# A change to a kernel

A Trainium2 kernel in raw Bass. Each change is traced through the code before it is run; then its result is given, and at the end why.

## The inputs

From the reference program:

~~~python
D_MODEL = 1024
BATCH = 1
SEQ = 512
DEPTH = 1
CHUNK = 64
Q_BLOCK = 128
HEAD_DIM = 64
H_FOX = 8
H_CHK = 8
W_FOX = H_FOX * HEAD_DIM
W_CHK = H_CHK * HEAD_DIM
LEFT_CHUNKS = 8
MAX_REL = 128
N_REL = 2 * MAX_REL + 1
N_BRANCH = 2
D_FF = 4 * D_MODEL
EPS = 1e-6
NEG = -1e30
N_IN = 3 * W_FOX + H_FOX + 3 * W_CHK + N_BRANCH * D_MODEL
SPLITS = tuple(np.cumsum([W_FOX, W_FOX, W_FOX, H_FOX, W_CHK, W_CHK, W_CHK]).tolist())
DEPTH_2 = 2
N_EVEN = (DEPTH_2 + 1) // 2
N_ODD = DEPTH_2 // 2
DN_ALPHA = (2.0 * DEPTH_2) ** 0.25
DN_BETA = (8.0 * DEPTH_2) ** -0.25
LN_EPS = 1e-5
RMS_EPS = 1e-6
GLA_HEADS = 4
GLA_DK = 64
GLA_DV = 128
GLA_GATE_RANK = 16
GLA_TAU = 16.0
GLA_QK = GLA_HEADS * GLA_DK
GLA_V = GLA_HEADS * GLA_DV
GLA_SPLITS = (GLA_QK, GLA_QK, GLA_V, GLA_V, GLA_GATE_RANK)
GLA_IN = sum(GLA_SPLITS)
GLA_OFFSETS = tuple(int(o) for o in np.cumsum(GLA_SPLITS)[:-1])
RW_HEADS = 8
RW_N = 64
RW_W = RW_HEADS * RW_N
RW_DECAY_RANK = 64
RW_A_RANK = 64
RW_GATE_RANK = 160
def setup_inputs(seed=0):
    out = dict(first_inputs(seed))
    for name, value in second_inputs(seed + 1).items():
        if name != "x":
            out[name + "_2"] = value
    return out
def setup_inputs(seed=0):
    import zlib
    import numpy as np
    out = dict(_drawn_inputs(seed))
    spreads = {}
    factors = {'norm1': 7.732,
     'norm2': 3.188,
     'gla_gate_b_2': 7.721,
     'gla_norm_g_2': 8.0,
     'rwkv_w2_2': 2.979,
     'rwkv_a0_2': 8.0,
     'rwkv_k_k_2': 8.0,
     'rwkv_k_a_2': 8.0,
     'rwkv_r_k_2': 3.261,
     'rwkv_ln_g_2': 8.0,
     'rwkv_ln_b_2': 8.0,
     'mla_q_norm_g_2': 8.0,
     'mla_w_q_b_2': 3.131,
     'mla_kv_norm_g_2': 8.0}
    for name, (base, spread) in spreads.items():
        noise = np.random.default_rng([zlib.crc32(name.encode()), seed]).standard_normal(out[name].shape)
        drawn = base * np.exp(spread * noise) if base else spread * noise
        out[name] = __import__('jax').numpy.asarray(drawn.astype(out[name].dtype))
    for name, factor in factors.items():
        out[name] = (out[name] * factor).astype(out[name].dtype)
    return out
~~~

## The kernel

This version passes the check below. Parts that the changes do not touch are left out, as marked.

~~~python
import math
from contextlib import ExitStack
import numpy as np
import concourse.bass as bass
from concourse import mybir
F32 = mybir.dt.float32
F32R = mybir.dt.float32r
BF16 = mybir.dt.bfloat16
I32 = mybir.dt.int32
ACT = mybir.ActivationFunctionType
ALU = mybir.AluOpType
AX = mybir.AxisListType
P = 128
T = 512
D = 1024
KD = D // P
NT = T // P
# ... lines 18 to 26 left out
MAX_REL = 128
# ... lines 28 to 30 left out
    def at(self, n):
        return self.sem, n + self.base
class Chain:
    def __init__(self, eng, signal, before=0):
        self.eng, self.counter, self.before, self.n = eng, signal, before, 0
# ... lines 36 to 41 left out
        self.nc, self.ctx, self.counters, self.stage_no, self.named = nc, ctx, {}, 0, 0
    def sb(self, ctx, name, shape, dtype=F32, side="left"):
        return ctx.enter_context(self.nc.sbuf_tensor(f"{name}_{self.stage_no}", shape, dtype, side=side))
    def alias(self, name, shape, dtype, at):
        return self.nc.alloc_sbuf_tensor_at(f"{name}_{self.stage_no}", shape, dtype, offset=at)
# ... lines 47 to 68 left out
    nc, ctx = core.nc, core.ctx
    core.x = core.sb(ctx, "x", [P, KD, T])
    core.ident = core.sb(ctx, "ident", [P, P])
    core.ident16 = core.sb(ctx, "ident16", [P, P], BF16)
    core.ones = core.sb(ctx, "ones", [P, 32])
    core.mean_ones = core.sb(ctx, "mean_ones", [P, P])
    core.head_ones = core.sb(ctx, "head_ones", [P, P])
    core.centre = core.sb(ctx, "centre", [P, P])
    core.head_ident = core.sb(ctx, "head_ident", [P, HD])
    core.causal_mask = core.sb(ctx, "causal_mask", [P, P], BF16)
    core.chunk_mask = core.sb(ctx, "chunk_mask", [P, P], BF16)
    core.tri = core.sb(ctx, "tri", [P, 3, P])
    core.in_chunk = core.sb(ctx, "in_chunk", [P, CPT, HD])
    core.scan_keep = core.sb(ctx, "scan_keep", [P, T])
    core.pick_pair_head = core.sb(ctx, "pick_pair_head", [P, 4, P])
    core.of_own_half = core.sb(ctx, "of_own_half", [P, 2, HD])
# ... lines 85 to 95 left out
    places, at = [], 0
# ... lines 97 to 102 left out
    core.places, core.row_tiles = places, -(-at // P)
    core.vec = core.sb(ctx, "vec", [P, core.row_tiles * P])
    core.v = {name: core.vec[:, at:at + n] for name, _, at, n in places}
# ... lines 106 to 111 left out
        part = core.head_ones[HD * h:HD * h + HD, HD * h:HD * h + HD]
# ... lines 113 to 143 left out
    core.AH = core.sb(ctx, "act_hi", [P, KD, T], F32R)
    core.AL = core.sb(ctx, "act_lo", [P, KD, T], F32R)
class Span:
    def __init__(self, signal, n):
        self.sem, self.before = signal.sem, signal.base
        signal.base += n
    def at(self, n):
        return self.sem, n + self.before
# ... lines 152 to 156 left out
        self.weights, self.g, self.n, self.load = weights, g, n, load
# ... lines 158 to 164 left out
        super().__init__(weights, g, n, pair.loads[which in "cd"])
        self.pair, self.which = pair, which
    def raw_there(self):
        w, i = self.weights, self.pair.i
        first, second = (w.landed_at(load) for load in self.pair.loads)
# ... lines 170 to 177 left out
        self.weights, self.i, self.loads = weights, i, loads
    def blocks(self):
        return [self.weights.halves_of(load, self.seven) for load in self.loads]
class Weights:
    LOADS = 3
    def __init__(self, core, ctx):
        self.parts, self.loads, self.pairs = [], [], 0
# ... lines 185 to 187 left out
        self.hi, self.lo, self.used = core.sig("w_hi_ready"), core.sig("w_lo_ready"), core.sig("w_used")
# ... lines 189 to 195 left out
        load.before, self.users[room] = self.users.get(room), load
# ... lines 197 to 201 left out
        part = Part(self, len(self.parts), kt * tiles * width, load)
# ... lines 203 to 205 left out
    def add_pair(self, kt, first, second):
        rooms = self.pairs % 2, self.LOADS - self.pairs % 2
        pair = Pair(self, self.pairs, [self.add_load(kt, pieces, P, room) for pieces, room in zip((first, second), rooms)])
        pair.loads[1].pair = pair
        self.pairs += 1
        pair.parts = [PairPart(self, len(self.parts) + n, T if which == "d" else 2 * T, pair, which)
                      for n, which in enumerate("abcd")]
        self.parts += pair.parts
        pair.loads[0].freed = [self.sums.at(4 * pair.i + 4), self.lo.at(pair.parts[0].g + 1)]
        pair.loads[1].freed = [self.lo.at(pair.parts[3].g + 1)]
# ... lines 216 to 224 left out
    def load(self, e, n):
# ... lines 226 to 229 left out
        if load.chunks == 2:
# ... lines 231 to 233 left out
            for half, dst in enumerate(load.pair.seven.extra):
                e.dma_start(dst.rearrange("p (k n) -> p k n", n=P), src[:, kt // 2 * half:kt // 2 * (half + 1), :])                 .then_inc(self.landed[load.room].sem, 16)
            return
        for k0, kt, at, width, src in load.pieces:
# ... lines 238 to 249 left out
class Job:
    def __init__(self, weights, name, tiles, kt, pieces, group=1):
        self.name, self.tiles, self.kt, self.group = name, tiles, kt, group
        self.parts = [weights.add(kt, min(group, tiles - u), pieces(u)) for u in range(0, tiles, group)]
    def bind(self, operand, ready, epilogue):
        self.operand, self.ready, self.epilogue = operand, ready, epilogue
    def part(self, u):
        return self.parts[u // self.group]
# ... lines 258 to 262 left out
    def factors(self, g, s, k):
        (w_hi, w_lo), at = g.split_of(self.part(s.u)), (s.u % self.group * self.kt + k) * P
        hi, lo = (x[:, s.cols] for x in self.operand(s, k))
        return (w_hi[:, at:at + P], hi), (w_hi[:, at:at + P], lo), (w_lo[:, at:at + P], hi)
class SevenJob(Job):
    def __init__(self, weights, name, tiles, kt, pieces):
        self.name, self.tiles, self.kt, self.group = name, tiles, kt, 1
        self.pairs = [weights.add_pair(kt, pieces(u), pieces(u + 1)) for u in range(0, tiles, 2)]
        self.parts = [part for pair in self.pairs for part in pair.parts]
    def bind_seven(self, seven):
        self.seven = seven
        for pair in self.pairs:
# ... lines 275 to 279 left out
class TokenJob(Job):
    def __init__(self, weights, name, kt, pieces, together=1):
        self.name, self.tiles, self.kt, self.group, self.together = name, NT, kt, NT, together
        self.parts = [weights.add(2, 1, pieces(k), T) for k in range(0, kt, 2)]
    def starts(self, u, k):
        return self.parts[k // 2] if u == 0 and k % 2 == 0 else None
    def ends(self, u, k):
        return self.parts[k // 2] if u == NT - 1 and k % 2 else None
    def factors(self, g, s, k):
        w_hi, w_lo = (w[:, k % 2 * T:k % 2 * T + T] for w in g.split_of(self.parts[k // 2]))
        hi, lo = (x[:, s.u * P:(s.u + 1) * P] for x in self.operand(s, k))
        return (hi, w_hi), (lo, w_hi), (hi, w_lo)
# ... lines 292 to 299 left out
        self.job, self.u, self.cols, self.group = job, u, cols, group
        self.pair = job.pairs[u // 2] if isinstance(job, SevenJob) else None
        self.starts = [job.starts(u, k) if cols.start == 0 else None for k in range(job.kt)]
        self.ends = [job.ends(u, k) if cols.stop == T else None for k in range(job.kt)]
# ... lines 304 to 312 stand in the diff
        self.w_hi = [core.sb(ctx, f"w_hi{r}", [P, KD * P], F32R) for r in range(self.SLOTS)]
        self.w_lo = [core.sb(ctx, f"w_lo{r}", [P, KD * P], F32R) for r in range(self.SLOTS)]
        self.first, self.end = jobs[0].parts[0].g, jobs[-1].parts[-1].g + 1
        self.subs = []
        tiles = [(j, u) for j in jobs for u in range(j.tiles)]
        starts = {j.name: next(n for n, tile in enumerate(tiles) if tile[0] is j) for j in jobs}
        starts["end"] = len(tiles)
        self.edges = {}
        n = 0
        while n < len(tiles):
            behind = next((name for name in norms if starts[name] == n + EDGE), None)
            ahead = next((name for name in norms if starts[name] == n), None)
            if behind or ahead:
                self.edges[behind or ahead, "tail" if behind else "head"] = len(self.subs)
                for h in range(2):
                    for i in range(EDGE):
                        group = 1 if behind else (EDGE, 2)[h] if i == 0 else 0 if i < (EDGE, 2)[h] else 1
                        self.subs.append(Sub(*tiles[n + i], HALVES[h], group))
                n += EDGE
            else:
                j, u = tiles[n]
                together = j.together if isinstance(j, TokenJob) else 2 if isinstance(j, SevenJob) or (j, u) == (pair, 0) else 1
                for i in range(together):
                    self.subs.append(Sub(j, u + i, WHOLE, 0 if i else together))
                n += together
        self.bank = bank or [core.ps(ctx, f"acc{r}", [P, T]) for r in range(self.BANKS)]
        few, before = False, {}
        partial, made, made_act, acts, dves, found = 0, 0, 0, 0, 0, {}
        for n, s in enumerate(self.subs):
            few = (few or s.job is few_banks) and not (s.job is pair and s.u == 2)
# ... lines 343 to 346 left out
            elif s.group:
                four = [4 * (s.pair.i % 2) + i for i in range(4)]
                s.banks, s.befores = [self.bank[b] for b in four], [before.get(b) for b in four]
                for i, b in enumerate(four):
                    before[b] = (lambda s=s, i=i: s.job.seven.emptied(s.pair.i, i)) if i < 2 else                         (lambda s=s: s.job.epilogue.emptied(self, self.subs[s.n + 1]))
# ... lines 352 to 355 left out
            for k, part in enumerate(s.ends):
# ... lines 357 to 360 left out
            if s.pair and s.group:
                s.last = n + 2 == len(self.subs) or self.subs[n + 2].pair is None
                s.carried = self.subs[n - 1].pair.parts[2:] if self.subs[n - 1].pair else []
                for k, part in enumerate(s.pair.parts):
# ... lines 365 to 376 left out
    def start_of(self, job):
        return next(s.n for s in self.subs if s.job is job)
    def last_sub(self, job, u):
        return [s for s in self.subs if s.job is job and s.u == u][-1]
    def sub_of(self, job, u, half):
        return next(s for s in self.subs if s.job is job and s.u == u and s.cols in (WHOLE, HALVES[half]))
# ... lines 383 to 386 left out
    def dve_through(self, e, n):
        if n >= 0 and self.subs[n].dves:
            e.wait_ge(*self.dve.at(self.subs[n].dves))
    def finished(self, s):
        if s.pair:
# ... lines 392 to 397 stand in the diff
        return [p for p, old in self.replaced() if old.ended_by == n and old.ended_in is None]
    def freed_at_once(self, n):
        return [] if n in self.late else self.freed_by(n)
    def freed_late(self, n):
        return self.freed_by(n - 1) if n - 1 in self.late else []
    def freed_in(self, n):
        return [p for p, old in self.replaced() if old.ended_in == n]
    def replaced(self):
        parts = self.weights.parts
        return [(p, parts[p.g - self.SLOTS]) for p in parts[self.first + max(self.SLOTS, self.given):self.end]]
    def next_of(self, part):
        g = part.g + self.SLOTS
        return [self.weights.parts[g]] if self.first + self.given <= g < self.end else []
    def first_parts(self):
        return self.weights.parts[self.first + self.given:min(self.first + self.SLOTS, self.end)]
    def split_high(self, e, part):
# ... lines 414 to 420 stand in the diff
        last.then_inc(w.hi.sem, 1)
    def split_low(self, e, part):
        w = self.weights
        e.wait_ge(*w.hi.at(part.g + 1))
        w_hi, w_lo = self.split_of(part)
        for at, src in part.sources():
            last = e.tensor_tensor(w_lo[:, at], src, w_hi[:, at].bitcast(F32), ALU.subtract)
        last.then_inc(w.lo.sem, 1)
    def multiply(self, e, group, between):
        w = self.weights
        kt = group[0].job.kt
        for k in range(kt):
            between(group[0].n + len(group) * k / kt, group[0].n + len(group) * (k + 1) / kt)
            for s in group:
# ... lines 435 to 444 left out
                if s.ends[k]:
                    last.then_inc(w.used.sem, 1)
                elif k == kt - 1:
                    last.then_inc(self.partial.sem, 1)
    def run(self, *hooks):
        w = self.weights
        block = self.ctx.enter_context(self.core.nc.Block())
        @block.sync
        def _(e):
            for hook in hooks:
                hook.sync_first(e)
            w.loads_before(e, w.parts[self.end - 1].load.n + 1 + w.LOADS)
# ... lines 457 to 465 left out
        def _(e):
# ... lines 467 to 469 left out
            for s in self.subs:
                if s.pair and s.group:
                    s.job.seven.multiply(e, s, between)
                elif s.group:
                    self.multiply(e, self.subs[s.n:s.n + s.group], between)
            between(len(self.subs), len(self.subs) + 99)
        @block.scalar
        def _(e):
            for part in self.first_parts()[:self.early]:
                self.split_high(e, part)
            for hook in hooks:
                hook.scalar_after(e, -1)
            for part in self.first_parts()[self.early:]:
                self.split_high(e, part)
            for s in self.subs:
                for n in range(s.n, s.n + s.group):
                    for hook in hooks:
                        hook.scalar(e, n, n + 0.5)
                    for part in self.freed_late(n):
                        self.split_high(e, part)
                    for hook in hooks:
                        hook.scalar(e, n + 0.5, n + 1)
                    for part in self.freed_in(n):
# ... lines 493 to 498 stand in the diff
                for hook in hooks:
                    hook.scalar_after(e, s.n)
            for hook in hooks:
                hook.scalar(e, len(self.subs), len(self.subs) + 99)
        @block.vector
        def _(e):
            for part in self.first_parts()[:self.early]:
                self.split_low(e, part)
            for hook in hooks:
                hook.vector_after(e, -1)
            for part in self.first_parts()[self.early:]:
                self.split_low(e, part)
            for s in self.subs:
                for n in range(s.n, s.n + s.group):
                    for hook in hooks:
                        hook.vector(e, n, n + 0.5)
                    for part in self.freed_late(n):
                        self.split_low(e, part)
                    for hook in hooks:
                        hook.vector(e, n + 0.5, n + 1)
                    for part in self.freed_in(n):
# ... lines 520 to 525 stand in the diff
                for hook in hooks:
                    hook.vector_after(e, s.n)
            for hook in hooks:
                hook.vector(e, len(self.subs), len(self.subs) + 99)
# ... lines 530 to 550 left out
class SevenProducts(Hook):
    def __init__(self, core, g, jobs, norm, high_at, low_at, sums_at, made_at, extra, extra_free, splits, free=None,
                 high_free=None):
        self.core, self.g, self.w, self.norm, self.splits, self.free = core, g, core.weights, norm, splits, free
        self.high_free = high_free
        self.subs = [s for s in g.subs if s.job in jobs and s.group]
        name = core.name_of_next
        self.hi, self.lo = (core.alias(name(f"t_{s}"), [P, 4, 4, T // 2], F32R, at) for s, at in
                            (("hi", high_at), ("lo", low_at)))
# ... lines 560 to 570 left out
        self.first_extra = next(load for s in self.subs for load in s.pair.loads if load.room == self.w.LOADS)
        for s in self.subs:
            s.acc = self.z[:, 0:2, :].rearrange("p h q -> p (h q)")
            g.subs[s.n + 1].halves = [bank[:, 0:T // 2] for bank in (s.banks[3], s.banks[2])]
    def gpsimd(self, e):
        core, half, w = self.core, T // 2, self.w
        if self.free:
            e.wait_ge(*self.free)
# ... lines 579 to 596 left out
        before = None
        s2, s1, s3, s4 = (self.S[:, n * T:(n + 1) * T] for n in range(4))
        for s in self.subs:
            pair, i = s.pair, s.pair.i
            (a11, a12), (a21, a22) = pair.blocks()
            if before:
                e.wait_ge(*w.sums.at(4 * i))
                e.wait_ge(*w.lo.at(before.parts[1].g + 1))
# ... lines 605 to 611 left out
            if before:
                e.wait_ge(*w.lo.at(before.parts[2].g + 1))
# ... lines 614 to 619 left out
    def multiply(self, e, s, between):
        w, g, i, half = self.w, self.g, s.pair.i, T // 2
        a, b, c, d = s.pair.parts
        (p1, p3), (p2, p6), (p5, p7), (p4, _) = (self.halves(bank) for bank in s.banks)
        first, second = slice(0, half), slice(half, T)
# ... lines 625 to 650 left out
        product(p2, a, 1, plain(1, first)).then_inc(w.used.sem, 1)
# ... lines 652 to 654 left out
        product(p5, b, 1, sums(0)).then_inc(w.used.sem, 1)
# ... lines 656 to 658 left out
        product(p3, c, 1, plain(1, second)).then_inc(w.used.sem, 1)
        e.wait_ge(*w.lo.at(d.g + 1))
        room(3)
        product(p4, d, 0, sums(3)).then_inc(w.used.sem, 1)
# ... lines 663 to 674 left out
    def scalar_after(self, e, n):
        for k, after in enumerate(self.splits):
            if n == after:
# ... lines 678 to 680 left out
                e.activation(self.hi[:, k, :, :], self.t[:, k, :, :], ACT.Copy).then_inc(self.t_hi.sem, 1)
    def vector_pair(self, e, s):
# ... lines 683 to 704 left out
        e.wait_ge(*w.used.at(c.g + 1))
# ... lines 706 to 709 left out
        e.wait_ge(*w.used.at(d.g + 1))
        e.tensor_tensor(p4, p4, z[:, 4, :], ALU.add).then_inc(w.added.sem, 1)
    def before_of(self, s):
        at = self.subs.index(s)
        return [self.subs[at - 1]] if at else []
    def vector_after(self, e, n):
        for k, after in enumerate(self.splits):
# ... lines 717 to 747 left out
    def __init__(self, dst, share, shift, first=0):
# ... lines 749 to 777 left out
    def __init__(self, core, alpha=1.0, x_ready=always):
# ... lines 779 to 855 left out
        first, second, y = self.gates[:, i, :], self.gates[:, i + KD, :], self.y[:, i % 2, :]
# ... lines 857 to 866 left out
        e.tensor_tensor(first, first, y, ALU.add).then_inc(g.made.sem, 1)
        e.wait_ge(*g.act_of(s))
        e.tensor_tensor(self.low(i), first, self.high(i).bitcast(F32), ALU.subtract).then_inc(g.dve.sem, 1)
class Lead(Hook):
# ... lines 871 to 876 stand in the diff
                e.activation(self.high(k), self.src(k), ACT.Copy).then_inc(self.hi.sem, 1)
    def vector_after(self, e, n):
# ... lines 879 to 884 stand in the diff
        e.wait_ge(*self.lo.at(k + 1))
class Through(Hook):
    def __init__(self, core, tile, func, after):
        self.tile, self.func, self.after = tile, func, after
        self.done = Span(core.sig("through"), len(after))
    def scalar_after(self, e, n):
        for k, after in enumerate(self.after):
            if after == n:
                e.activation(self.tile(k), self.tile(k), self.func).then_inc(self.done.sem, 1)
    def wait(self, e):
        e.wait_ge(*self.done.at(len(self.after)))
class Square:
    def __init__(self, k, cols, h, after, before):
        self.k, self.cols, self.h, self.after, self.before = k, cols, h, after, before
class Norm(Hook):
    RING, LATE_SQUARES = T * 4, False
    def __init__(self, core, src, n, squares, high=None, low=None, in_place=True, g=None, b=None, eps=0.0, features=D,
                 spans=HALVES, level=(-1, -1), root=(0, 0), scale=(-1, -1), ready=None, readers=(), lane=0, free=None, free_bank=None):
        self.core, self.src, self.n, self.high, self.low, self.in_place = core, src, n, high, low, in_place
        self.g, self.b, self.eps, self.features, self.spans, self.ready = g, b, eps, features, spans, ready
        self.squares, self.level_after, self.root_before = squares, level, root
        self.scale_after = [[(after, 0, n)] if isinstance(after, int) else after for after in scale]
        self.readers, self.lane, self.free, self.free_bank = readers, lane, free, free_bank
# ... lines 908 to 917 left out
        self.hi, self.lo = Span(core.sig("norm_hi"), split * H * n), Span(core.sig("norm_lo"), split * H * (n - odd))
        self.lo_pool = Span(core.sig("norm_lo_pool"), split * H * odd)
        place = 0
        for i, q in enumerate(squares):
# ... lines 922 to 938 left out
        bank, at = (self.core.stat_bank[h], T // 2) if self.H == 2 else (self.core.stat_bank[1], 0)
# ... lines 940 to 951 left out
    def take_sum(self, e, q):
        e.wait_ge(*self.squared.at(q.n + 1))
        if q.n == 0 and self.free:
# ... lines 955 to 979 left out
    def wait(self, e, s, k):
        for h, reader in enumerate(self.readers):
# ... lines 982 to 985 left out
        sums, level, at = self.sums_of(h), self.stat_of(h, 0), h * self.quarter
# ... lines 987 to 1002 left out
    def part_low(self, e, h, k, lo):
        e.wait_ge(*self.hi.at(h * self.n + k + 1))
# ... lines 1005 to 1023 left out
    def scalar_after(self, e, n):
        for h in range(self.H):
            for q in self.squares:
                if q.after == n and (q.h == h if self.LATE_SQUARES else h == 0):
# ... lines 1028 to 1032 left out
                    elif self.free:
                        e.wait_ge(*self.free)
# ... lines 1035 to 1043 left out
    def part_high(self, e, h, k):
        e.wait_ge(*self.scaled.at(h * self.n + k + 1))
        e.activation(self.high(k)[:, self.spans[h]], self.out(h, k), ACT.Copy).then_inc(self.hi.sem, 1)
# ... lines 1047 to 1050 left out
class LayerNorm(Norm):
    LATE_SQUARES = True
    def __init__(self, core, mean=(0, 0), centre=(-1, -1), **kinds):
# ... lines 1054 to 1059 left out
    def gpsimd(self, e):
# ... lines 1061 to 1073 left out
        if self.high is not None:
            for h in range(2):
                for n, k in enumerate((1, 3, 5, 7, 0, 2, 4, 6)):
                    x = self.src(k)[:, HALVES[h]]
                    e.wait_ge(*(self.hi if k % 2 else self.lo).at(h * self.n + k + 1 if k % 2 else h * EDGE + k // 2 + 1))
# ... lines 1079 to 1082 left out
    def part_high(self, e, h, k):
# ... lines 1084 to 1087 left out
        else:
            e.activation(self.high(k)[:, HALVES[h]], x, ACT.Identity, bias=self.b[:, k:k + 1]).then_inc(self.hi.sem, 1)
    def part_low(self, e, h, k, lo):
        if lo is self.lo_pool:
            return super().part_low(e, h, k, lo)
        e.wait_ge(*self.hi.at(h * self.n + k + 1))
# ... lines 1094 to 1120 left out
def norm_space(core, ctx, layer_norms=True, at=None, bank=None):
# ... lines 1122 to 1127 left out
    core.norm_squares = buffer("norm_squares", [P, Norm.RING])
    core.norm_stat = buffer("norm_stat", [P, 2, 3, P])
    if layer_norms:
        core.norm_total = buffer("norm_total", [P, T])
    else:
        core.norm_y = buffer("norm_y", [P, 4, T // 2])
    core.stat_bank = bank or [core.ps(ctx, f"norm_bank{n}", [P, T]) for n in range(2)]
def tile_of(x, at=0):
    return lambda k: x[:, at + k, :]
def operand_of(high, low, at=0):
# ... lines 1138 to 1149 left out
    for h, first in enumerate((tail, tail + EDGE)):
# ... lines 1151 to 1158 left out
    return LayerNorm(core, squares=squares, mean=(a + 1.5, head + 0.5), centre=(a, b), level=(a + 1, b),
                     root=(a + 4.25, head + 3.25), scale=([(b - 1, 0, 4), (b, 4, KD)], b), **kinds)
WINDOW = 2 * P
class Start(Hook):
    EARLY, LATE = (0, 1), (2, 3)
    def __init__(self, core, ctx, A, x_tok_at, scratch_at, bank):
        self.core, self.source, self.bank = core, A["x"][0].rearrange("(t p) d -> t p d", p=P), bank
# ... lines 1166 to 1181 left out
        self.normed, self.hi, self.lo = (Span(core.sig(f"start_{s}"), KD) for s in ("normed", "hi", "lo"))
# ... lines 1183 to 1188 left out
    def sync_first(self, e):
        core, weights = self.core, self.core.weights
# ... lines 1191 to 1196 left out
        for _, src, at, n in core.places:
# ... lines 1198 to 1200 left out
        core, g = self.core, self.gemm
# ... lines 1202 to 1206 left out
        core.n_ident = chain.n
# ... lines 1208 to 1210 left out
        core.n_masks = chain.n
# ... lines 1212 to 1258 left out
    def vector_after(self, e, n):
        if n == -1:
# ... lines 1261 to 1269 left out
            e.wait_ge(*self.core.weights.lo.at(1))
# ... lines 1271 to 1284 left out
    def low(self, e, k):
        e.wait_ge(*self.hi.at(k + 1))
        e.scalar_tensor_tensor(out=self.core.AL[:, k, :], in0=self.bank[k][:, :], scalar=self.g[:, k:k + 1],
                               in1=self.core.AH[:, k, :].bitcast(F32), op0=ALU.mult, op1=ALU.subtract).then_inc(self.lo.sem, 1)
    def scalar_after(self, e, n):
        if n == -1:
# ... lines 1291 to 1297 left out
            for k in range(KD):
                e.wait_ge(*self.normed.at(k + 1))
                e.activation(self.core.AH[:, k, :], self.bank[k][:, :], ACT.Identity, scale=self.g[:, k:k + 1])\
                 .then_inc(self.hi.sem, 1)
# ... lines 1302 to 1314 left out
    def __init__(self, core, bank, places, queries, keys, values, out, bias, ready, before=None, apart=False, turn=2,
                 split=None):
        self.core, self.UNITS = core, len(places)
# ... lines 1318 to 1322 left out
        self.before, self.apart, self.split = before, apart, split
# ... lines 1324 to 1432 left out
def pair_attention_space(core, ctx, at=None):
# ... lines 1434 to 1437 left out
    core.pair_attention_space = (probs, probs_T,
                                 core.sb(ctx, "neg_max", [P, 4]), core.sb(ctx, "exp_sums", [P, 4]),
                                 core.sb(ctx, "inverse_sums", [P, 4]))
class MixSplit:
    DIRECT = (6, 7)
    def __init__(self, core, src, high, low, steps, free):
        self.src, self.high, self.low, self.steps, self.free = src, high, low, steps, free
        self.hi, self.lo = Span(core.sig("split_hi"), KD), Span(core.sig("split_lo"), KD)
    def scalar_step(self, e, m):
        for k, step in enumerate(self.steps):
            if m == step:
                if k == 0:
                    e.wait_ge(*self.free)
                e.wait_ge(*self.attention.kept.at(k + 1))
                e.activation(self.high(k), self.src(k), ACT.Copy).then_inc(self.hi.sem, 1)
    def vector_step(self, e, m):
        for k, step in enumerate(self.steps):
            if m == step:
                e.wait_ge(*self.hi.at(k + 1))
                e.tensor_tensor(self.low(k), self.src(k), self.high(k).bitcast(F32), ALU.subtract).then_inc(self.lo.sem, 1)
    def high_of_bank(self, e, r, bank):
        e.activation(self.high(r), bank[:, :], ACT.Copy).then_inc(self.hi.sem, 1)
    def low_of_bank(self, e, r, bank):
        e.wait_ge(*self.hi.at(r + 1))
# ... lines 1462 to 1465 left out
class Forget(Hook):
    def __init__(self, core, ctx, fa, scratch_at, forget_bias, qs, ks):
        H = 8
# ... lines 1469 to 1481 left out
    def vector_after(self, e, n):
        z, steps = self.z[:, :], self.steps
        if n == self.n:
            e.wait_ge(*self.loaded.at(16))
            e.wait_ge(*self.g.act_of(self.g.subs[n]))
# ... lines 1487 to 1514 left out
class Relative(Hook):
    def __init__(self, core, ctx, rel_bias, scratch, near, window):
        H = 8
# ... lines 1518 to 1526 left out
    def gpsimd(self, e):
        H, last, ext, near = self.H, 2 * MAX_REL, self.ext, self.near
# ... lines 1529 to 1660 left out
class RopeLoad(Hook):
    def __init__(self, rope, free):
        self.rope, self.free = rope, free
    def gpsimd(self, e):
        e.wait_ge(*self.free)
# ... lines 1666 to 1681 left out
    def at(self, name, it=0, ahead=0):
        return self.counter.at(it * len(self.names) + (ahead * len(self.names) + self.index[name]))
# ... lines 1684 to 1696 left out
class Gla(Hook):
# ... lines 1698 to 1739 left out
    def gpsimd(self, e):
        e.wait_ge(*self.free)
        e.dma_start(self.w2[:, :], self.weights).then_inc(self.loaded.sem, 16)
# ... lines 1743 to 1969 left out
class LowRank(Hook):
# ... lines 1971 to 1980 left out
    def gpsimd(self, e):
        w2, a2, g2 = self.sources
        e.wait_ge(*self.free)
# ... lines 1984 to 1987 left out
def rwkv_chunks_stage(core, rw, decay, rate, gate, o, o_at, G, F, at):
# ... lines 1989 to 2018 left out
    with ExitStack() as c:
# ... lines 2020 to 2105 left out
        def _(e):
            def free(name):
# ... lines 2108 to 2269 left out
            def step(pair):
                tail, chain, ahead = pair(0), pair(1), pair(2)
# ... lines 2272 to 2317 left out
        def _(e):
# ... lines 2319 to 2409 left out
            def step(pair):
                tail, chain, ahead = pair(0), pair(1), pair(2)
# ... lines 2412 to 2457 left out
        def _(e):
# ... lines 2459 to 2505 left out
            def step(pair):
                tail, chain, ahead = pair(0), pair(1), pair(2)
# ... lines 2508 to 2544 left out
class States(Hook):
# ... lines 2546 to 2580 left out
    def left_ready(self, e, s, k):
        if s.u == 0:
            e.wait_ge(*self.dve.of(f"lead{k}"))
# ... lines 2584 to 2659 left out
    def low(self, e, t):
        cols = slice(t * P, (t + 1) * P)
        e.wait_ge(*self.act.of(f"hi{t}"))
        self.dve.mark(e.tensor_tensor(self.core.AL[:, 4:8, cols], self.o[:, 4:8, cols], self.core.AH[:, 4:8, cols].bitcast(F32),
                                      ALU.subtract), f"lo{t}")
    def lead_low(self, e, k):
        e.wait_ge(*self.act.of(f"lead{k}"))
# ... lines 2667 to 2741 left out
    def scalar(self, e, n, _):
# ... lines 2743 to 2762 left out
        elif n == 6:
            self.high(e, 2)
            self.high(e, 3)
            self.g.split_high(e, self.part(5))
        elif n == 7:
            self.g.split_high(e, self.part(6))
            self.g.split_high(e, self.part(7))
# ... lines 2770 to 2787 left out
def plan(core, A):
    w, jobs = core.weights, core.jobs
# ... lines 2790 to 2806 left out
    add("last_gates", 4, KD, columns(w_in, gate + 12 * P, KD))
# ... lines 2808 to 2815 left out
    add("glr", 1, KD, columns(even, 12 * P, KD))
    add("gla_qk", 4, KD, columns(even, 0, KD))
    jobs["gla_v"] = TokenJob(w, "gla_v", KD, wide_columns(even, T), 2)
# ... lines 2819 to 2825 left out
    for layer, mixed in enumerate(("even_w_out_2", "mla_w_out_2")):
# ... lines 2827 to 2833 left out
        for c, (first, n) in enumerate(CHUNKS):
# ... lines 2835 to 2857 left out
                    add(f"qr{quad}", 1, 6, heads(q_b, 6, quad, HD, ROPE))
                add(f"qn{quad}", 2, 6, heads(q_b, 6, 2 * quad, 0, HD))
CHUNKS = [(0, 6), (6, 8), (14, 8)]
def first_attentions(core, ctx, A, scratch, o, o_at, wide, wide_at):
# ... lines 2862 to 2868 stand in the diff
    window = core.alias("rel_window", [P, 8, WINDOW], F32, o_at + 4 * T * 4)
    bank = [core.ps(ctx, f"bank{n}", [P, T]) for n in range(8)]
    start = Start(core, ctx, A, wide_at + 8 * T * 4, o_at, bank)
    forget = Forget(core, ctx, fa, chk_at, A["forget_bias"], qs, ks)
    relative = Relative(core, ctx, A["rel_bias"], scratch, near, window)
# ... lines 2874 to 2877 left out
            J[f"{name}_{part}"].bind(operand_of(core.AH, core.AL), normed, epilogue)
    J["fa"].bind(operand_of(core.AH, core.AL), normed, Keep(lambda u: fa))
    keep_all("fox", KeepHeads(lambda head: qs[:, head, :], scale=HD ** -0.5), KeepHeads(lambda head: ks[:, head, :]),
             Keep(tile_of(fox_v)))
# ... lines 2882 to 2888 stand in the diff
        return lambda head: tensor[HD * (head % 2):HD * (head % 2) + HD, head // 2, :]
    def values_of(v):
        return lambda kt, head: v[:, kt, HD * head:HD * head + HD]
    def fox_ready(e, n):
        if n == 0:
            start.wait_end(e)
            forget.wait(e)
            e.wait_ge(*g.act_of(g.last_sub(J["fox_v"], NT - 1)))
# ... lines 2897 to 2902 left out
    def near_bias(e, s, head, keys):
        window = min(keys, WINDOW)
        return e.matmul(s[:, keys - window:keys], core.ident[:, :], near[:, head, WINDOW - window:WINDOW],
                        start=False, stop=True)
    first, second = g.start_of(J["chk_q"]), g.start_of(J["gates"])
    fox = PairAttention(core, bank[2:8], [first + 0.25 + 0.315 * n for n in range(32)], lambda head: qs[0:HD + 1, head, :],
                    lambda head: ks[0:HD + 1, head, :], values_of(fox_v), tile_of(o), causal, fox_ready)
    chk = PairAttention(core, bank[2:8], [second + 0.25 + 0.315 * n for n in range(32)], head_rows(chk_q), head_rows(chk_k), values_of(chk_v),
                    tile_of(o, 4), near_bias, chk_ready, fox, apart=True)
    g.late = range(first, len(g.subs) - 1)
    g.run(start, relative, forget, fox, chk)
    core.stage_no += 1
def mix_and_ffn(core, ctx, A, o, o_at, wide, wide_at):
# ... lines 2916 to 2918 left out
    hid_at = nc.sbuf_base
    hid_hi, hid_lo = (core.sb(ctx, f"hid_{s}", [P, KD, T], F32R) for s in ("hi", "lo"))
    tmp_at = nc.sbuf_base
    r, y = (core.sb(ctx, f"tmp_{s}", [P, 2, T]) for s in "ry")
    act = operand_of(core.AH, core.AL)
    lead = Lead(core, tile_of(o), tile_of(hid_hi), tile_of(hid_lo), [k // 2 - 1 for k in range(KD)])
    sigmoids = Through(core, tile_of(wide), ACT.Sigmoid, [-1] * 3 + [0] * 3 + [1] * 3 + [2] * 3)
    def branch_ready(e, s, k):
        if s.u < 2:
            lead.wait(e, 4 * s.u + k)
# ... lines 2929 to 2936 left out
    J["last_gates"].bind(act, always, Keep(tile_of(wide, 12), ACT.Sigmoid))
# ... lines 2938 to 2943 left out
    v = core.alias("gla_v", [P, NT, T], F32, hid_at + 5 * 2 * T * 4)
    gate_at = nc.sbuf_base
# ... lines 2946 to 2950 left out
    J["glr"].bind(act, normed, Keep(tile_of(wide, 15)))
    J["gla_qk"].bind(act, normed, Keep(tile_of(wide, 8)))
    J["gla_v"].bind(act, always, Keep(tile_of(v)))
    J["gla_gate"].bind(act, always, Keep(tile_of(gate)))
    J["rw"].bind(act, always, KeepShifted(tile_of(wide), core.v["mu"], shift))
# ... lines 2956 to 2962 stand in the diff
    there = lambda name, u: g.act_of(g.last_sub(J[name], u))
    gla = Gla(core, ctx, A, g.start_of(J["gla_v"]), (hid_at, tmp_at, o_at + 4 * T * 4, wide_at + 12 * T * 4),
              (tile_of(wide, 8), tile_of(wide, 10), wide[:, 15, :], v, gate, o), bank[2:8])
    gla.ready(g.dve_of(g.last_sub(J["branch"], 2 * KD - 1)), final, there("glr", 0), there("gla_qk", 3), there("gla_v", NT - 1), there("gla_gate", NT - 1))
    core.low_rank.last = len(g.subs) - 1
    core.low_rank.free = gla.dve.of(f"yb{NT - 1}")
    g.run(lead, sigmoids, norm2, final, shift, gla, core.low_rank)
    core.stage_no += 1
class SwigluFfn:
# ... lines 2972 to 2999 left out
    def norms(self, g, behind_ffn):
# ... lines 3001 to 3005 left out
def even_out_to_end(core, ctx, A, o, o_at, out):
    J, nc, size = core.jobs, core.nc, T * 4
    act_at = nc.sbuf_base
# ... lines 3009 to 3012 left out
    hid_at = nc.sbuf_base
    hid_hi, hid_lo = (core.sb(ctx, f"hid_{s}", [P, KD, T], F32R) for s in ("hi", "lo"))
    qs, ks = (core.alias(f"mla_{s}", [P, 2, 4, T], F32, hid_at + n * KD * size) for n, s in enumerate("qk"))
    tmp_at = nc.sbuf_base
# ... lines 3017 to 3026 left out
    kv_hi, kv_lo = (core.alias(f"kv_{s}", [P, 2, T], F32R, tmp_at + n * 2 * size) for n, s in enumerate(("hi", "lo")))
# ... lines 3028 to 3030 left out
    qr, swapped = (core.alias(f"mla_{s}", [P, 2, T], F32, act_at + (n * KD + 6) * size) for n, s in
                   enumerate(("qr", "swapped")))
    pair_attention_space(core, ctx, norm_at)
    act = operand_of(core.AH, core.AL)
    end = TokenEnd(core, ctx, A, out, values_at, norm_at + 4 * size)
    odd = SwigluFfn(core, 1, tmp, hid_hi, hid_lo, ["mix1"], token_end=end)
# ... lines 3037 to 3056 left out
    split = MixSplit(core, tile_of(o), tile_of(core.AH), tile_of(core.AL), SPLIT_STEPS, core.weights.used.at(J["qn3"].parts[-1].g + 1))
# ... lines 3058 to 3069 left out
    q_norm = Norm(core, tile_of(o), 6, [Square(k, WHOLE, 0, there[k], there[k] + 1.5) for k in range(6)],
                  tile_of(core.AH), tile_of(core.AL), g=core.v["q_g"], eps=1e-6, features=MLA_Q, spans=(WHOLE,),
                  level=(v0 - 1,), root=(v0 + 3,), scale=(v0 + 2,), readers=(g.start_of(J["qr0"]),), lane=1,
                  free=kv_norm.summed.at(2), free_bank=kv_norm.inverted.at(1),
# ... lines 3074 to 3143 left out
class TokenEnd(Hook):
# ... lines 3145 to 3195 left out
    def count(self, e, t, half):
        e.wait_ge(*self.g.dve_of(self.subs[t][half]))
# ... lines 3198 to 3274 left out
~~~

## The check

Each version is built for the chip and then run in the instruction-level simulator with its race detector on. The run must end, and the outputs must be finite and agree with the reference within bounds. A version can fail by a data race, a semaphore race, a deadlock, NaN or inf, wrong values, a read of memory that it has not written, or a refusal by the build. The simulator fills memory that was never written with NaN and refuses most reads of bytes that still belong to an earlier tile.

## Change 1, to the kernel above

~~~diff
--- before.py
+++ after.py
@@ -304,9 +304,9 @@
 class Gemm:
     BANKS, FEW = 6, 2
     def __init__(self, core, ctx, jobs, norms=(), first_parts=9, slots=5, few_banks=None, bank=None, given=0, few_first=None,
-                 pair=None):
+                 pair=None, ahead=None, home=None):
         self.core, self.ctx, self.weights, self.jobs, self.early = core, ctx, core.weights, jobs, first_parts
-        self.given = given
+        self.given, self.ahead, self.home = given, ahead, home
         self.SLOTS = slots
         self.late = range(0)
         on_boundary(core, ctx, "w_gap", 512)
@@ -392,6 +392,10 @@
             return self.weights.added.at(5 * s.pair.i + (5 if s.u % 2 else 4))
         return self.weights.used.at(s.ends[-1].g + 1) if s.ends[-1] else self.partial.at(s.partial)
     def split_of(self, part):
+        if self.ahead and part.g == self.end:
+            return self.ahead
+        if self.home and part.g == self.first:
+            return self.home
         slot = (part.g - self.first) % self.SLOTS
         return self.w_hi[slot], self.w_lo[slot]
     def freed_by(self, n):
@@ -414,7 +418,7 @@
         w = self.weights
         for there in part.raw_there():
             e.wait_ge(*there)
-        if part.g >= self.first + self.SLOTS:
+        if self.first + self.SLOTS <= part.g < self.end:
             e.wait_ge(*w.used.at(part.g - self.SLOTS + 1))
         for at, src in part.sources():
             last = e.activation(self.split_of(part)[0][:, at], src, ACT.Copy)
@@ -493,6 +497,8 @@
                         self.split_high(e, part)
                 if s.pair and s.group:
                     s.job.seven.scalar_pair(e, s)
+                if self.ahead and s is self.subs[-1]:
+                    self.split_high(e, w.parts[self.end])
                 s.job.epilogue.scalar(e, self, s)
                 for part in self.freed_at_once(s.n):
                     self.split_high(e, part)
@@ -520,6 +526,8 @@
                         self.split_low(e, part)
                 if s.pair and s.group:
                     s.job.seven.vector_pair(e, s)
+                if self.ahead and s is self.subs[-1]:
+                    self.split_low(e, w.parts[self.end])
                 s.job.epilogue.vector(e, self, s)
                 for part in self.freed_at_once(s.n):
                     self.split_low(e, part)
@@ -871,6 +879,7 @@
     def __init__(self, core, src, high, low, after=(-1,) * KD):
         self.src, self.high, self.low, self.after = src, high, low, after
         self.hi, self.lo = Span(core.sig("lead_hi"), len(after)), Span(core.sig("lead_lo"), len(after))
+        self.free = [None] * len(after)
     def scalar_after(self, e, n):
         for k, after in enumerate(self.after):
             if after == n:
@@ -879,6 +888,8 @@
         for k, after in enumerate(self.after):
             if after == n:
                 e.wait_ge(*self.hi.at(k + 1))
+                if self.free[k]:
+                    e.wait_ge(*self.free[k])
                 e.tensor_tensor(self.low(k), self.src(k), self.high(k).bitcast(F32), ALU.subtract)\
                  .then_inc(self.lo.sem, 1)
     def wait(self, e, k):
@@ -2862,7 +2873,9 @@
     J, nc = core.jobs, core.nc
     chk_v, chk_at = core.sb(ctx, "chk_v", [P, NT, T]), nc.sbuf_base
     chk_q, chk_k = (core.sb(ctx, f"chk_{s}", [P, 4, T]) for s in "qk")
-    fox_v, near = core.sb(ctx, "fox_v", [P, NT, T]), core.sb(ctx, "near", [P, 8, WINDOW])
+    fox_v, core.ahead_at = core.sb(ctx, "fox_v", [P, NT, T]), nc.sbuf_base - NT * T * 4
+    near = core.sb(ctx, "near", [P, 8, WINDOW])
+    ahead = tuple(core.alias(f"ahead_{s}", [P, KD * P], F32R, core.ahead_at + n * KD * P * 4) for n, s in enumerate(("hi", "lo")))
     pair_attention_space(core, ctx)
     qs, ks = (core.alias(f"fox_{s}", [P, 8, T], F32, wide_at + n * 8 * T * 4) for n, s in enumerate("qk"))
     fa = core.alias("fa", [P, T], F32, chk_at + 8 * T * 4)
@@ -2882,7 +2895,7 @@
     keep_all("chk", Keep(tile_of(chk_q), scale=HD ** -0.5), Keep(tile_of(chk_k)), Keep(tile_of(chk_v)))
     J["gates"].bind(operand_of(core.AH, core.AL), normed, Keep(tile_of(wide)))
     names = ["fa"] + [f"{name}_{part}" for name in ("fox", "chk") for part in "qkv"] + ["gates"]
-    g = Gemm(core, ctx, [J[name] for name in names], first_parts=0, given=1, slots=4, few_banks=J["chk_q"], bank=bank)
+    g = Gemm(core, ctx, [J[name] for name in names], first_parts=0, given=1, slots=4, few_banks=J["chk_q"], bank=bank, ahead=ahead)
     start.gemm = g
     forget.place(g, g.last_sub(J["fa"], 0).n)
     def head_rows(tensor):
@@ -2956,7 +2969,9 @@
     J["rw_tail"].bind(act, always, KeepShifted(tile_of(wide, 14), core.v["mu_tail"], shift, 14))
     names = ["last_gates", "branch", "mix"] + [f"{s}{c}" for c in range(4) for s in ("up", "down")]
     names += ["glr", "gla_qk", "gla_v", "gla_gate", "rw", "rw_tail"]
-    g = Gemm(core, ctx, [J[name] for name in names], norms=("up0", "glr"), few_banks=J["gla_v"], bank=bank)
+    g = Gemm(core, ctx, [J[name] for name in names], norms=("up0", "glr"), few_banks=J["gla_v"], bank=bank, given=1,
+             home=tuple(core.alias(f"home_{s}", [P, KD * P], F32R, core.ahead_at + n * KD * P * 4) for n, s in enumerate(("hi", "lo"))))
+    lead.free = [None] * 4 + [core.weights.used.at(J["last_gates"].parts[0].g + 1)] * 4
     shift.behind = g.start_of(J["gla_v"])
     norm2 = rms_between(core, g, "up0", J["mix"], core.v["norm2"], False)
     final = rms_between(core, g, "glr", J["down3"], core.v["final"], True)
~~~

### Trace

1. The diff, in order.
- Gemm constructor: new `ahead` and `home` pairs of (hi, lo) tensors; `given` is kept.
- `split_of`: part `self.end` maps to `ahead`, part `self.first` maps to `home`; slot arithmetic is unchanged.
- `split_high`: the `used` wait now applies only for `first + SLOTS <= g < end`.
- Scalar and vector loops: at the last sub, before its epilogue, part `end` is split (`w.hi`, `w.lo`).
- `Lead`: a `free` list, with an optional wait before each low write.
- `first_attentions`: `core.ahead_at` is the start of `fox_v`; two aliases `ahead_hi` and `ahead_lo` lie there; the Gemm gets `ahead`.
- `mix_and_ffn`: Gemm with `given=1` and `home` aliases at the same address; `lead.free` is set for tiles 4 to 7.

2. Sizes and address. `fox_v` is `[P, NT, T]` F32, which is 4·512·4 = 8192 bytes per partition. The tuple on its line evaluates `core.sb(...)` first, so `nc.sbuf_base - NT * T * 4` is the start of `fox_v`, as `hid_at = nc.sbuf_base` elsewhere treats the base as the next free byte. `ahead_hi` takes KD·P·4 = 4096 bytes at +0 and `ahead_lo` 4096 at +4096: exactly 8192, so `near` is not touched. No new space is allocated. `last_gates` is added with 4 tiles, KD and group 1, so a part is 8·1·128 = 1024 elements, which fits each alias.

3. Is `fox_v` still being read when scalar writes `ahead_hi`? PE reads it through `values_of(fox_v)` in the fox attention, whose turns start at `first + 0.25 + 0.315 * n`, n = 0..31. The last is at first + 10.015. `chk_q`, `chk_k` and `chk_v` make 4 + 4 + 4 = 12 subs before `gates`, and gates fill `wide` tiles 0 to 11 (`last_gates` keeps from tile 12), so 12 more subs. The split stands at sub first + 23. A few pipeline turns of tail still leave a wide margin in program order.

4. Is that program order backed by a wait? `split_high` for part `end` skips `w.used`, and its `raw_there` wait concerns only the loaded weights. What orders it comes from earlier work. Parts for later gates subs are split with `e.wait_ge(*w.used.at(part.g - self.SLOTS + 1))`. With SLOTS = 4, the split of part end−1, issued before on scalar, waits for `used` of part end−5, a gates part at about sub first + 19. That increment hangs on a PE matmul issued after the fox value matmuls. The Trainium skill's TensorE page states that MATMULs start and complete in program order, so the increment covers those reads. This closes the WAR for scalar.

5. Vector writes `ahead_lo` after `e.wait_ge(*w.hi.at(part.g + 1))`, that is, after scalar's activation of the same part, which followed the wait in step 4. The second half of `fox_v` is covered through that chain. The epilogue writes of `fox_v` came before PE's reads (`fox_ready` waits `act_of` the last `fox_v` sub), so WAW follows as well.

6. Do the `w.hi` and `w.lo` counts stay in order? `hi` is counted as g + 1. Part end−1 replaces part end−5, freed before the last sub; with `g.late = range(first, len(subs) - 1)` even a part freed late at sub n−1 is split inside the `freed_late(n)` loop, which stands before the new lines. So part `end` is next on both engines. The last sub is a gates tile with `together` 1, so `s is self.subs[-1]` is met with group 1.

7. Can scalar wait for ever on the landing of part `end`? Sync runs `loads_before(e, w.parts[self.end - 1].load.n + 1 + w.LOADS)`, which names loads beyond the last part's own. The room of part `end`'s load is freed by `lo` of parts earlier in order, already split on vector. Vector blocks on scalar, scalar on a DMA, and the DMA on earlier vector work: no cycle. PE's last sub needs nothing from part `end`.

8. Next Gemm: `first` equals the old `end` if `last_gates` follows `gates` in the plan; the lines between are left out, but `add("last_gates", ...)` heads the second stage's parts and `first`/`end` treat parts as consecutive. `given=1` makes `first_parts` parts first+1 to first+4, so part `first` is not split twice and `hi` is not counted twice. `replaced()` starts at first + max(5, 1) = first + 5, whose slot is 0, and waits `used.at(first + 1)`. Slot 0 was simply idle before; the wait is conservative and satisfied by sub 0.

9. Who owns the `home` bytes in the second stage? The first stage lays down `chk_v`, `chk_q`, `chk_k` at 8192 bytes each, so `ahead_at` is stage base + 24576. The second has `hid_hi` at 16384 bytes and then `hid_lo`. If `hid_at` is the same base, 24576 is `hid_lo` tile 4, and the 8192 bytes are tiles 4 to 7 exactly. Three lines before `hid_at` are left out; an allocation there would shift this, and that is not visible. The `[None] * 4 + [...] * 4` shape agrees with the equal-base layout.

10. Who overwrites tiles 4 to 7 first? `Lead` with `after = k // 2 - 1`: k = 4, 5 after sub 1, k = 6, 7 after sub 2, on vector. Each now waits `used.at(last_gates part 0 + 1)`, incremented by the last matmul of sub 0. Lead's highs go to `hid_hi`, bytes 0 to 16383. Sub 0 needs only `home` and the activations, so vector's wait cannot close a cycle. `branch` waits on lead lows later, after four last_gates subs. `gla_v` at hid_at + 20480 overlaps but is written far later, and Gla's weight load waits `self.free`.

11. Does `home` read something unwritten? Nobody writes under the name `home`, but the bytes are those of `ahead`, same dtype F32R, same shape and offsets, written by a Copy activation and a VectorE subtract into F32R. PE's `lo` wait for part `first` is met by the earlier stage's increments; those wait lines (435 to 444) are left out. Both new operands are SBUF tensors on engines that already produce such splits, with no PSUM added.

12. Weighing. The riskiest new access is scalar's write of `ahead_hi` over `fox_v` without its own `used` wait; the `used` wait of the preceding splits plus PE order closes it. The second is `hid_lo` over `home`, closed by `e.wait_ge(*self.free[k])`, resting on an unseen equal base. No printed line shows a fault, so the forecast is a pass; the leftover risk is a race from an address mismatch.

Verdict before the run: it passes the check (chance of passing: 82 in 100).

### Result

The version read memory that it had not written, or went out of bounds.

~~~text
RuntimeError: Attempt to read data for sbuf tensor home_hi_1_3236 (id: 88) accessed memory that's potentially conflicting with
  - ahead_hi_0_49 (line 46, 
~~~

## Trying a fix

The message refuses a read through `home_hi_1_3236` (id 88), because its bytes conflict with `ahead_hi_0_49`; line 46, which is `alias`, stands with the latter, and there the message is cut. In stage 0 `split_high` writes part `end` through `ahead_hi`. In `mix_and_ffn` the change makes new tensors with `core.alias(f"home_{s}", ...)` at the same offset, and `split_of` hands them to PE for part `first`. Nobody ever writes through `home_hi` or `home_lo`, so those bytes still belong to `ahead`. Step 11 saw the two names but took equal bytes as enough. The repair must carry the written handles themselves over the stage boundary. Rewriting through `home` would repeat the split, so the pair is kept on `core`; this mends `home_lo` too. No other printed line of the change reads through a second handle.

~~~diff
--- before.py
+++ after.py
@@ -2876,5 +2876,5 @@
     fox_v, core.ahead_at = core.sb(ctx, "fox_v", [P, NT, T]), nc.sbuf_base - NT * T * 4
     near = core.sb(ctx, "near", [P, 8, WINDOW])
-    ahead = tuple(core.alias(f"ahead_{s}", [P, KD * P], F32R, core.ahead_at + n * KD * P * 4) for n, s in enumerate(("hi", "lo")))
+    ahead = core.ahead_split = tuple(core.alias(f"ahead_{s}", [P, KD * P], F32R, core.ahead_at + n * KD * P * 4) for n, s in enumerate(("hi", "lo")))
     pair_attention_space(core, ctx)
     qs, ks = (core.alias(f"fox_{s}", [P, 8, T], F32, wide_at + n * 8 * T * 4) for n, s in enumerate("qk"))
@@ -2971,5 +2971,5 @@
     names += ["glr", "gla_qk", "gla_v", "gla_gate", "rw", "rw_tail"]
     g = Gemm(core, ctx, [J[name] for name in names], norms=("up0", "glr"), few_banks=J["gla_v"], bank=bank, given=1,
-             home=tuple(core.alias(f"home_{s}", [P, KD * P], F32R, core.ahead_at + n * KD * P * 4) for n, s in enumerate(("hi", "lo"))))
+             home=core.ahead_split)
     lead.free = [None] * 4 + [core.weights.used.at(J["last_gates"].parts[0].g + 1)] * 4
     shift.behind = g.start_of(J["gla_v"])
~~~

PE now reads part `first` through the handles that scalar and vector wrote, at unchanged addresses, so both refusals should go. No space, instruction or count is added. What the stop may have hidden is the layout: if `hid_at` is not the first stage's base, other `hid_lo` tiles than 4 to 7 cover these bytes, and `lead.free` guards the wrong ones. The run reached the read, which speaks for the first stage's waits, so a pass is likely. Chance of passing: 84 in 100.

The patched version passed the check.

The run confirms that the refusal of reads through a second handle is gone, and it shows no race on the `hid_lo` tiles; it was not run on a chip. The patch only quiets the check: addresses, instructions and waits are as in the failing version. It gives up nothing of the change. The equal base of the two stages rests on left-out lines, and `lead.free` was not tested apart from the other hunks.

## Why change 1 failed

The rule that decides the case is the check's stated one: it "refuses most reads of bytes that still belong to an earlier tile". Before the change each of the two Gemms read part `first` from its own `w_hi` and `w_lo`, so writer and reader shared a tensor.

By the code, a chip would likely read the intended values with either version, since an operand is an address there and only the checker objects (not run).

The trace in hindsight. Step 11 asked the right question and closed it wrongly: "Nobody writes under the name `home`, but the bytes are those of `ahead`, same dtype F32R, same shape and offsets". It assumed that ownership goes by address, while `alias` builds a new tensor at each call. The step had itself seen that `home` has no writer, and step 8 had seen that `given=1` keeps part `first` from being split again; together these should have turned the forecast.

Step 12 repeated the slip by ranking the write over `fox_v` and the address as the risks. Its sentence that no printed line shows a fault was false: the new `home` aliases and the line of `split_of` that hands them to PE are both in the diff. The patched version drops the new `home` aliases, keeps the line of `split_of` as it was, and passes.

Step 3's count of 12 subs for the chk jobs holds: the lines that add those jobs are left out, but each of the three tensors has four tiles, and grouping the tiles of a `TokenJob` does not change the number of subs.

To carry over. When data is handed from one stage to the next through two alias tensors at one address, look for a write under the reader's own tensor; this check refuses most such reads if only the other alias was written.
